# A change to a kernel

A Trainium2 kernel in raw Bass. Each change is traced through the code before it is run; then its result is given, and at the end why.

## The inputs

From the reference program:

~~~python
D_MODEL = 1024
BATCH = 1
SEQ = 256
DEPTH = 2
D_FF = 2816
CHUNK = 128
A_GROUPS = 4
A_GROUP_CH = 128
A_HALF = A_GROUPS * A_GROUP_CH
N_HEADS = 8
HEAD_DIM = 64
ATT_W = N_HEADS * HEAD_DIM
IDX_HEADS = 8
IDX_DIM = 64
TOPK_MAX = 256
Q_BLOCK = 128
ROPE_THETA = 10000.0
EPS = 1e-6
SPLIT_SIZES = (A_HALF, A_HALF, ATT_W, ATT_W, ATT_W, IDX_HEADS * IDX_DIM, IDX_DIM, IDX_HEADS, D_MODEL, D_MODEL)
SPLIT_POINTS = tuple(int(v) for v in np.cumsum(SPLIT_SIZES)[:-1])
N_IN = int(sum(SPLIT_SIZES))
N_HEADS_2 = 4
BRANCH_WIDTH = N_HEADS_2 * HEAD_DIM
N_BRANCHES = 4
RMS_EPS = 1e-6
DSW_PATTERNS = ((128, 1), (512, 4), (2048, 16))
MLA_Q_RANK = 192
MLA_KV_RANK = 128
MLA_NOPE_DIM = 64
MLA_ROPE_DIM = 32
MLA_V_DIM = 64
NSA_CMP_BLOCK = 32
NSA_CMP_STRIDE = 16
NSA_CMP_HIDDEN = 128
NSA_SEL_BLOCK = 64
NSA_TOP_N = 16
NSA_WINDOW = 512
NSA_KV_DIM = 64
NSA_FORCE_SCORE = 1e9
N_ALIBI_HEADS = 8
D_IN = sum(w for _, w in IN_SPLITS)
_drawn_inputs = setup_inputs
def setup_inputs(seed=0):
    out = dict(first_inputs(seed))
    for name, value in second_inputs(seed + 1).items():
        if name != "x":
            out[name + "_2"] = value
    return out
def setup_inputs(seed=0):
    import zlib
    import numpy as np
    out = dict(_drawn_inputs(seed))
    spreads = {}
    factors = {'b_gate': 7.769,
     'gmlp_ln_g': 4.687,
     'gmlp_ln_b': 8.0,
     'mla_q_norm_2': 8.0,
     'mla_kv_norm_2': 7.045,
     'nsa_pos_2': 4.08,
     'nsa_b1_2': 8.0,
     'nsa_b2_2': 8.0,
     'b_merge_2': 8.0}
    for name, (base, spread) in spreads.items():
        noise = np.random.default_rng([zlib.crc32(name.encode()), seed]).standard_normal(out[name].shape)
        drawn = base * np.exp(spread * noise) if base else spread * noise
        out[name] = __import__('jax').numpy.asarray(drawn.astype(out[name].dtype))
    for name, factor in factors.items():
        out[name] = (out[name] * factor).astype(out[name].dtype)
    return out
~~~

## The kernel

This version passes the check below. Parts that the changes do not touch are left out, as marked.

~~~python
from contextlib import ExitStack
import numpy as np
import concourse.bass as bass
from concourse import mybir
ALU = mybir.AluOpType
ACT = mybir.ActivationFunctionType
AX = mybir.AxisListType
F32 = mybir.dt.float32
F16 = mybir.dt.float16
BF16 = mybir.dt.bfloat16
P = 128
D = 1024
T = 256
TT = T // P
DEPTH = 2
DK = D // P
FF = 2816
FK = FF // P
EPS = 1e-6
NEG = -1e30
TAKEN = -3e38
PACK = 384
HD = 64
BW = 256
TOPK = 64
NCMP = 15
# ... lines 27 to 30 left out
STAGES = ("F0", "A0", "F1", "F2", "A1", "F3", "B0", "B1", "N2")
# ... lines 32 to 36 left out
STREAMS = {s: 2 if s == "B0" else 1 for s in STAGES}
RAW_BANK = (5, 7)
ROOT_BANK = (6, 4)
# ... lines 40 to 147 left out
def half_keys(s):
    return ([(s, n, 2) for n in range(HEAD[s])] + [(s, n, t) for t in range(TT) for n in range(HEAD[s], DK)])
def half_of(s, n, t):
    return (s, n, 2 if n < HEAD[s] else t)
def span(t):
    return slice(0, T) if t == 2 else slice(t * P, t * P + P)
# ... lines 154 to 156 left out
    at, out = 0, {}
# ... lines 158 to 176 left out
    def by(self, key):
        assert self.keys[self.n] == key, (self.sem.name, self.keys[self.n], key)
        self.n += 1
        return self.sem
    def at(self, key):
        return self.sem, self.count[key]
# ... lines 183 to 189 left out
def build(nc, x_in, w_in, par_in, gm_in, const_in, out):
    ctx = ExitStack()
    with ctx:
        def sb(name, shape, dtype=F32):
            return ctx.enter_context(nc.sbuf_tensor(name, shape, dtype))
        def signal(name, keys):
            return Signal(nc, ctx, name, keys)
# ... lines 197 to 199 left out
        xT = sb("xT", [P, DK, T])
# ... lines 201 to 205 left out
        small_eps = sb("small_eps", [P, TT])
        rcol_n = sb("rcol_n", [P, 2, TT])
        half_bias = sb("half_bias", [P, DEPTH * 6 * DK])
        ones = sb("ones", [P, P])
        eps = sb("eps", [P, 2])
        sq = sb("sq", [P, 2, T])
        acc = sb("acc", [P, T])
        diag = sb("diag", [P, T])
        rcol = sb("rcol", [P, 2, TT])
        WORK = 21200
        work = sb("work", [P, WORK])
        ps = ctx.enter_context(nc.psum_tensor("ps", [P, 8, 512], F32))
# ... lines 218 to 233 left out
        def param(name):
            a, b = PAR[name]
            return par[:, a:b]
# ... lines 237 to 294 left out
        rope_b2, _ = area(e, 4, T)
        cmp_pT, e = area(e, 4, T)
        outs, _ = area(0, DK, T)
        sq_n, e = area(16384, 2, T)
        acc_n, _ = area(e, T)
        x_landed = [ctx.enter_context(nc.semaphore(f"x_landed{i}")) for i in range(4)]
        par_landed = ctx.enter_context(nc.semaphore("par_landed"))
        ident_landed = ctx.enter_context(nc.semaphore("ident_landed"))
        con_landed = ctx.enter_context(nc.semaphore("con_landed"))
        gm_landed = ctx.enter_context(nc.semaphore("gm_landed"))
        slot_landed = [ctx.enter_context(nc.semaphore(f"slot{j}_landed")) for j in range(SLOTS)]
        written = ctx.enter_context(nc.semaphore("written"))
        def chunk_landed(c):
            return slot_landed[c % SLOTS], 16 * (c // SLOTS + 1)
        norms = STAGES
        split = signal("split", [(c, h) for c in range(NCHUNK) if SPLIT[c] for h in range(2) if SIZE[c] > HALF * h])
        done = signal("done", tile_order())
        chunk_done = signal("chunk_done", [c for c in range(NCHUNK) if LAST[c][1]])
        x_done = signal("x_done", [k for s in STAGES[1:] for k in half_keys(s)])
        half_done = signal("half_done", [(s, n) for s in STAGES[:-1] for n in range(HEAD[after(s)], DK)])
# ... lines 315 to 321 stand in the diff
        rooted = signal("rooted", by_half)
        inverted = signal("inverted", by_half)
        diag_made = signal("diag_made", by_half)
        spread = signal("spread", by_half)
        inverted_n = signal("inverted_n", ["N1"])
        diag_n = signal("diag_n", ["N1"])
        spread_n = signal("spread_n", ["N1"])
        x_normed = signal("x_normed", range(DK))
        inner = [s for s in norms if s != "N2"]
        normed = signal("normed", [(s, k, t) for s in inner for t in range(TT) for k in range(DK)])
        high = signal("high", [(s, k, t) for s in inner for t in range(TT) for k in range(DK)])
        low = signal("low", [(s, k, t) for s in inner for t in range(TT) for k in range(DK)])
        last_out = signal("last_out", range(DK))
        silu_done = signal("silu_done", [(s, j) for s in FFNS for j in range(FK)])
        hid_raw = signal("hid_raw", [(s, j) for s in FFNS for j in range(FK)])
        hid_high = signal("hid_high", [(s, j) for s in FFNS for j in range(FK)])
        hid_low = signal("hid_low", [(s, j) for s in FFNS for j in range(FK)])
        mixers = [s for s in STAGES if s in MIX_A + MIX_B]
        roped = {s: ROPED_A if s in MIX_A else ROPED_B for s in mixers}
        cos_done = signal("cos_done", [(s,) + r for s in mixers for r in roped[s]])
# ... lines 342 to 381 left out
        cmp_exps = signal("cmp_exps", MIX_B)
        cmp_probs = signal("cmp_probs", MIX_B)
        cmp_turned = signal("cmp_turned", MIX_B)
        cmp_copied = signal("cmp_copied", MIX_B)
        cmp_mixed = signal("cmp_mixed", MIX_B)
        stick_scores = signal("stick_scores", MIX_B)
        stick_z = signal("stick_z", MIX_B)
        stick_ln = signal("stick_ln", MIX_B)
        stick_sp = signal("stick_sp", MIX_B)
        stick_sums = signal("stick_sums", MIX_B)
        stick_exponent = signal("stick_exponent", MIX_B)
        stick_probs = signal("stick_probs", MIX_B)
        stick_mixed = signal("stick_mixed", MIX_B)
        merge_tanh = signal("merge_tanh", [(s, br, n) for s in MIX_B for br in range(4) for n in range(DK)])
        merged = signal("merged", [(s, br, n) for s in MIX_B for br in range(3) for n in range(DK)])
        def taken(s, tile):
            by_dve = ROPED_A if s in MIX_A else BY_DVE_B
            return (taken_dve if tile in by_dve else taken_act).at((s,) + tile)
        def layer(s):
# ... lines 401 to 406 stand in the diff
            return v.rearrange("p (o m) -> p o m", o=1).to_broadcast([P, n, v.shape[-1]])
        with nc.Block() as block:
            @block.sync
            def _(sp):
                def chunk(c):
                    if c >= SLOTS:
                        end, runs_on = LAST[c - SLOTS]
                        sp.wait_ge(*(chunk_done.at(c - SLOTS) if runs_on else done.at(end)))
                    sp.dma_start(ring[:, c % SLOTS, 0:SIZE[c]], w_in[:, START[c]:START[c + 1]]
                                 ).then_inc(slot_landed[c % SLOTS], 16)
                for i in range(4):
                    sp.dma_start(xT[:, 2 * i:2 * i + 2, :], x_in[:, 2 * i:2 * i + 2, :]).then_inc(x_landed[i], 16)
                for c in range(NCHUNK):
                    if c == 3:
                        sp.dma_start(con[:, P:NCONST], const_in[:, P:NCONST]).then_inc(con_landed, 16)
                    if c == SLOTS:
                        sp.dma_start(gm[:, :], gm_in[0]).then_inc(gm_landed, 16)
                    if c == PLACE["F2", "gate", 8][0][0]:
                        sp.wait_ge(*done.at(("A0", "out", DK - 1)))
# ... lines 426 to 443 left out
            def _(pe):
                seen = set()
                def weights(c, a, b):
                    for h in range(a // HALF, (b - 1) // HALF + 1):
                        if (c, h) not in seen:
                            seen.add((c, h))
# ... lines 450 to 453 left out
                def step(bank, key, k, kt, rhs, m=P, ends=True):
# ... lines 455 to 459 left out
                    mm = nc.tensor.matmul(bank, w_low[:, slot, a:a + m], rhs(k, 0), start=False, stop=(k == kt - 1))
                    if ends and k == kt - 1:
                        mm.then_inc(done.by(key), 1)
                    elif ends and PLACE[key][k + 1][0] != c:
                        mm.then_inc(chunk_done.by(c), 1)
                    return mm
                def tile(bank, key, kt, rhs, m=P):
                    for k in range(kt):
                        step(bank, key, k, kt, rhs, m)
                def tile_tok(bank, key, piece, t, n):
                    for k in range(DK):
                        c, a = PLACE[piece][k]
                        weights(c, a, a + n)
                        slot, at_rest = c % SLOTS, (lambda part: hP[:, k, part, t * P:t * P + P])
                        nc.tensor.matmul(bank, at_rest(0), w_high[:, slot, a:a + n], start=(k == 0), stop=False)
                        nc.tensor.matmul(bank, at_rest(0), w_low[:, slot, a:a + n], start=False, stop=False)
                        mm = nc.tensor.matmul(bank, at_rest(1), w_high[:, slot, a:a + n], start=False, stop=(k == DK - 1))
                    mm.then_inc(done.by(key), 1)
                def h_part(k, part):
                    return hP[:, k, part, :]
# ... lines 480 to 490 stand in the diff
                    nc.tensor.matmul(ps[:, ROOT_BANK[t], 0:P], ones[:, :], diag[:, span(t)], start=True, stop=True
                                     ).then_inc(spread.by((s, t)), 1)
                def first_tiles(s, keys):
                    for t in range(TT):
                        for k in range(DK):
                            pe.wait_ge(*low.at((s, k, t)))
                            for b, key in enumerate(keys):
                                behind = FIRST_LAG[b] if s == "F0" and t == 0 else 0
                                for j in range(k - behind, k - behind + 1 if k < DK - 1 else DK):
                                    if j >= 0:
                                        step(ps[:, b, span(t)], key, j, DK, lambda k, part: hP[:, k, part, span(t)], ends=(t == 1))
                            if s != "F0" and t == 0 and k == 1:
                                norm_sums(s, 1)
                            if s != "F0" and t == 0 and k == 4:
                                norm_spread(s, 1)
                def last_tiles(s, kind, kt, rhs, sums_at, spread_at):
                    nxt = after(s)
                    for n in range(HEAD[nxt], DK):
                        for k in range(kt):
                            mm = step(ps[:, n, 0:P], (s, kind, n), k, kt, lambda k, part: rhs(k, part)[:, 0:P], ends=False)
                        mm.then_inc(half_done.by((s, n)), 1)
                    i = 0
                    for n in range(HEAD[nxt], DK):
                        pe.wait_ge(*x_done.at(half_of(nxt, LATE_BANK[n], 0)))
                        for k in range(kt):
                            step(ps[:, LATE_BANK[n], 0:P], (s, kind, n), k, kt, lambda k, part: rhs(k, part)[:, P:T])
                            i += 1
                            if i == sums_at:
                                norm_sums(nxt, 0)
                            if i == spread_at:
                                norm_spread(nxt, 0)
# ... lines 522 to 545 left out
                def scores(s, u, q, k):
                    for h in range(0, 4, 2):
                        for i in range(2):
                            nc.tensor.matmul(ps[:, 4 + h + i, 0:P], q(h + i)[:, 0:P], k(h + i)[:, 0:P], start=True, stop=True)
                        for i in range(2):
                            mm = nc.tensor.matmul(ps[:, 4 + h + i, P:PACK], q(h + i)[:, P:T], k(h + i)[:, 0:T],
                                                  start=True, stop=True)
                    mm.then_inc(scores_ready.by((s, u)), 1)
                def turn(s, u):
                    pe.wait_ge(*probs_ready.at((s, u)))
                    for h in range(4):
                        for a in range(0, PACK, P):
                            mm = nc.tensor.transpose(ps[:, 4 + h, a:a + P], probs[:, h, a:a + P], const("ident"))
                    mm.then_inc(turned.by((s, u)), 1)
                def mix_values(v):
                    for h in range(4):
                        o = HD * (h % 2)
                        nc.tensor.matmul(ps[o:o + HD, 4 + h // 2, 0:T], v(0, h), probsT[:, h, 0:T], start=True, stop=False)
                        mm = nc.tensor.matmul(ps[o:o + HD, 4 + h // 2, P:T], v(1, h), probsT[:, h, T:PACK],
                                              start=False, stop=True)
                    return mm
# ... lines 567 to 569 left out
                def mixer_a(s):
# ... lines 571 to 628 left out
                    for g in range(4):
                        for t in range(TT):
                            mm = nc.tensor.matmul(ps[:, 4 + g, t * P:t * P + P], va_tok[:, t, g * P:g * P + P],
                                                  gmlp("w_s")[:, g * P:g * P + P], start=True, stop=True)
                        mm.then_inc(tokens_mixed.by((s, g)), 1)
# ... lines 634 to 646 left out
                def mixer_b(s):
# ... lines 648 to 656 left out
                    def gemm(kind, n):
# ... lines 658 to 667 left out
                        elif kind == "lat":
                            for j in range(3):
                                pe.wait_ge(*lat_squared.at((s, j)))
                            for t in range(TT):
                                ts = slice(t * P, t * P + P)
                                nc.tensor.matmul(ps[:, b, t:t + 1], lat_sq[:, 0, ts], ones[:, 0:1], start=True, stop=False)
                                nc.tensor.matmul(ps[:, b, t:t + 1], lat_sq[0:HD, 1, ts], ones[0:HD, 0:1], start=False, stop=True)
                                mm = nc.tensor.matmul(ps[:, b, 2 + t:3 + t], lat_sq[:, 2, ts], ones[:, 0:1], start=True, stop=True)
                            mm.then_inc(done.by(end), 1)
                        elif kind == "rkv":
                            pe.wait_ge(*lat_spread.at(s))
                            nc.tensor.matmul(ps[:, b, 0:T], ones[:, :], diag[:, :], start=True, stop=True
# ... lines 680 to 698 left out
                        elif kind == "hid":
                            pe.wait_ge(*blk_low.at(s))
                            for k in range(16):
                                ks = slice(k * NCMP, (k + 1) * NCMP)
                                mm = parts(ps[:, b, 0:NCMP], (s, "w1", n), k, 0, P, lambda part: blkP[:, n, part, ks], k == 0, k == 15)
                            mm.then_inc(done.by(end), 1)
# ... lines 705 to 736 left out
                    if s == "B0":
                        pe.wait_ge(*diag_n.at("N1"))
                        nc.tensor.matmul(ps[:, 5, 0:T], ones[:, :], diag[:, :], start=True, stop=True).then_inc(spread_n.by("N1"), 1)
# ... lines 740 to 779 left out
                    for h in range(4):
                        for t in range(TT):
                            a = (h // 2 * TT + t) * NCMP
                            mm = nc.tensor.matmul(ps[:, 4 + h % 2, a:a + NCMP], head(c_qkT, 0, h)[:, t * P:t * P + P],
                                                  half(k_cmpT, h), start=True, stop=True)
                    mm.then_inc(cmp_scores.by(s), 1)
                    merge(0, 6)
                    pe.wait_ge(*cmp_probs.at(s))
                    for h in range(4):
                        for t in range(TT):
                            a = (h * TT + t) * NCMP
                            mm = nc.tensor.transpose(ps[0:NCMP, 6 + h // 2, (h % 2 * TT + t) * P:(h % 2 * TT + t + 1) * P],
                                                     cmp_p[:, a:a + NCMP], const("ident"))
                    mm.then_inc(cmp_turned.by(s), 1)
                    merge(0, 7)
                    pe.wait_ge(*cmp_copied.at(s))
                    for h in range(4):
                        o = HD * (h % 2)
                        mm = nc.tensor.matmul(ps[o:o + HD, 4 + h // 2, 0:T], v_cmp[0:NCMP, :], cmp_pT[0:NCMP, h, :],
                                              start=True, stop=True)
                    mm.then_inc(cmp_mixed.by(s), 1)
# ... lines 801 to 803 left out
                    for h in range(4):
                        q, k = head(d_qkT, 0, h), head(d_qkT, 2, h)
                        nc.tensor.matmul(ps[:, 4 + h, 0:T], k[:, 0:P], q, start=True, stop=True)
                        mm = nc.tensor.matmul(ps[:, 4 + h, T:PACK], k[:, P:T], q[:, P:T], start=True, stop=True)
                    mm.then_inc(stick_scores.by(s), 1)
# ... lines 809 to 811 left out
                    for h in range(4):
# ... lines 813 to 815 left out
                        mm = nc.tensor.matmul(ps[:, 4 + h, P:T], ones[:, :], sp_h[:, T:PACK], start=False, stop=True)
                    mm.then_inc(stick_sums.by(s), 1)
# ... lines 818 to 828 left out
                    if s in ("F0", "N2"):
                        for t in range(TT) if s == "F0" else (1,):
                            norm_sums(s, t)
                        for t in range(TT) if s == "F0" else (1,):
                            norm_spread(s, t)
                    if s in FFNS:
                        ffn(s)
                    elif s in MIX_A:
                        mixer_a(s)
                    elif s in MIX_B:
                        mixer_b(s)
            @block.scalar
            def _(act):
                own = Chain(nc, ctx, act, "act_chain")
                def square(s, n, t):
                    if s == "F0":
                        act.wait_ge(x_landed[n // 2], 16)
                    else:
                        act.wait_ge(*x_done.at((s, n, t)))
# ... lines 848 to 865 stand in the diff
                    else:
                        nc.scalar.activation(rcol[:, 0, t:t + 1], sums_x, ACT.Sqrt, scale=1.0 / D, bias=eps[:, 0:1]
                                             ).then_inc(rooted.by((s, t)), 1)
                def diagonal(s, t):
                    act.wait_ge(*inverted.at((s, t)))
                    nc.scalar.activation(diag[:, span(t)], const("ident"), ACT.Copy, scale=rcol[:, 1, t:t + 1]
                                         ).then_inc(diag_made.by((s, t)), 1)
                def high_part(s, k, t):
                    act.wait_ge(*normed.at((s, k, t)))
                    nc.scalar.activation(hP[:, k, 0, span(t)], ps[:, RAW_BANK[k % 2], 0:P], ACT.Copy
                                         ).then_inc(high.by((s, k, t)), 1)
                def first_norm(s):
                    for n in range(DK):
                        square(s, n, 2)
                    root(s, 0), root(s, 1)
                    act.wait_ge(ident_landed, 16)
                    diagonal(s, 0), diagonal(s, 1)
                    for t in range(TT):
                        for k in range(DK):
                            high_part(s, k, t)
                def norm(s):
                    nc.scalar.preload_act_table(ACT.Sqrt)
# ... lines 888 to 921 left out
                    if s == "B0":
                        act.wait_ge(*inverted_n.at("N1"))
                        for t in range(TT):
                            ins = nc.scalar.activation(diag[:, span(t)], const("ident"), ACT.Copy, scale=rcol_n[:, 1, t:t + 1])
# ... lines 926 to 935 left out
                def exps(s, u, scale=1.0):
                    act.wait_ge(*shifts_ready.at((s, u)))
                    for h in range(4):
                        for t, (a, b) in enumerate(HALVES):
                            ins = nc.scalar.activation(ps[:, 4 + h, a:b], ps[:, 4 + h, a:b], ACT.Exp,
                                                       scale=scale, bias=negmax[:, t, h:h + 1], accum_out=sums[:, t, h:h + 1])
# ... lines 942 to 948 left out
                def mixer_a(s):
# ... lines 950 to 957 left out
                    def take(kind, n):
                        b = BANK_A[kind, n]
                        act.wait_ge(*done.at((s, kind, n)))
                        if kind == "wi":
                            ins = nc.scalar.activation(wi_tok[:, n, :], ps[:, b, 0:8], ACT.Copy, scale=idx_scale)
# ... lines 963 to 969 left out
                        else:
                            g = n + DK * (kind == "gb")
                            at = 2 * DK * layer(s) + g
                            ins = nc.scalar.activation(tanh_g[:, g, :], ps[:, b, 0:T], ACT.Tanh, scale=0.5,
# ... lines 974 to 1010 left out
                    nc.scalar.activation(small[:, 20:22], small[:, 13:16:2], ACT.Sqrt, bias=eps[:, 0:1]
# ... lines 1012 to 1022 left out
                def mixer_b(s):
# ... lines 1024 to 1032 left out
                    def gate(kind, n):
# ... lines 1034 to 1037 left out
                        nc.scalar.activation(sig2[:, i % 4, :], ps[:, BANK_B[kind, n], 0:T], ACT.Tanh, scale=0.5
                                             ).then_inc(gate_tanh.by((s, kind, n)), 1)
                    def latent(j, kind, rows, dst):
                        b = BANK_B[kind, 0]
                        act.wait_ge(*done.at((s, kind, 0)))
                        nc.scalar.activation(lat_sq[0:rows, (0, 2, 1)[j], :], ps[0:rows, b, 0:T], ACT.Square
                                             ).then_inc(lat_squared.by((s, j)), 1)
                        nc.scalar.activation(dst, ps[0:rows, b, 0:T], ACT.Copy, scale=latent_gain(l, j, rows)
                                             ).then_inc(lat_high.by((s, j)), 1)
                    def take(kind, n):
# ... lines 1048 to 1059 left out
                        elif kind == "bv":
                            act.wait_ge(*lat_rooted.at(s))
                            ins = nc.scalar.activation(b_v[:, n, :], ps[:, b, 0:BW], ACT.Copy, scale=lat_r[:, 2 + n:3 + n])
                        elif kind == "rkv":
                            ins = nc.scalar.activation(kv_scale, src, ACT.Copy)
                        elif kind == "lat":
                            nc.scalar.activation(lat_std[:, 0:2], ps[:, b, 0:2], ACT.Sqrt, scale=0.5, bias=eps[:, 1:2])
                            ins = nc.scalar.activation(lat_std[:, 2:4], ps[:, b, 2:4], ACT.Sqrt, scale=1.0 / P, bias=eps[:, 0:1])
                        elif kind == "cvg":
                            nc.scalar.activation(c_g[:, n, :], ps[:, b, P:140], ACT.Tanh, scale=0.5
                                                 ).then_inc(cg_tanh.by((s, n)), 1)
                            ins = nc.scalar.activation(c_vg[:, n, :], ps[:, b, 0:P], ACT.Copy)
                        elif kind == "hid":
                            ins = nc.scalar.activation(cmp_hid[:, n, :], ps[:, b, 0:NCMP], ACT.Gelu_apprx_tanh,
                                                       bias=param("b1")[:, 2 * l + n:2 * l + n + 1])
                        elif kind == "kcmp":
                            ins = nc.scalar.activation(k_cmpT, ps[:, b, 0:NCMP], ACT.Identity, bias=param("b2_k")[:, l:l + 1])
# ... lines 1077 to 1081 left out
                    def merge(br, n):
# ... lines 1083 to 1092 left out
                        nc.scalar.activation(sig2[:, p % 4, :], ps[:, b, 0:T], ACT.Tanh, scale=0.5, bias=half_bias[:, at:at + 1]
# ... lines 1094 to 1101 left out
                    for t in range(TT):
                        ins = nc.scalar.activation(diag[:, t * P:t * P + P], const("ident"), ACT.Copy, scale=lat_r[:, 2 + t:3 + t])
# ... lines 1104 to 1147 left out
                    own.link(nc.scalar.activation(ps[:, 4:8, 0:PACK], ps[:, 4:8, 0:PACK], ACT.Exp, scale=-1.0))
# ... lines 1149 to 1160 left out
                            z_parts(s, n - 1, zP, 5 + 2 * ((n - 1) % 2))
                    z_parts(s, DK - 1, zP, 7)
                act.dma_start(par[:, :], par_in).then_inc(par_landed, 16)
                act.dma_start(con[:, 0:P], const_in[:, 0:P]).then_inc(ident_landed, 16)
                nc.scalar.preload_act_table(ACT.Sqrt)
                act.wait_ge(*set_up.at("memory"))
                for s in STAGES:
                    if s == "F0":
                        first_norm(s)
                    else:
                        norm(s)
                    if s in FFNS:
                        ffn(s)
                    elif s in MIX_A:
                        mixer_a(s)
                    elif s in MIX_B:
                        mixer_b(s)
            @block.vector
            def _(dve):
# ... lines 1180 to 1198 stand in the diff
                def scaled(s, k, t):
                    dve.wait_ge(*spread.at((s, t)))
                    g = (both_gains if s == "B0" else param("g_" + s))[:, k:k + 1]
                    x, r = xT[:, k, span(t)], ps[:, ROOT_BANK[t], 0:P]
                    if s == "N2":
                        ins = nc.vector.scalar_tensor_tensor(outs[:, k, span(t)], x, g, r, ALU.mult, ALU.mult)
                        if t == 1:
                            ins.then_inc(last_out.by(k), 1)
                        return
                    if k >= 2:
                        dve.wait_ge(*low.at((s, k - 2, t)))
                    elif t == 1:
                        dve.wait_ge(*low.at((s, k + 6, 0)))
                    nc.vector.scalar_tensor_tensor(ps[:, RAW_BANK[k % 2], 0:P], x, g, r, ALU.mult, ALU.mult
                                                   ).then_inc(normed.by((s, k, t)), 1)
                def low_part(s, k, t):
                    if s == "N2":
                        return
                    dve.wait_ge(*high.at((s, k, t)))
                    nc.vector.tensor_tensor(hP[:, k, 1, span(t)], ps[:, RAW_BANK[k % 2], 0:P], hP[:, k, 0, span(t)], ALU.subtract
                                            ).then_inc(low.by((s, k, t)), 1)
                def row_tiles(s, t):
                    scaled(s, 0, t)
                    for k in range(1, DK):
                        scaled(s, k, t)
                        low_part(s, k - 1, t)
                    low_part(s, DK - 1, t)
# ... lines 1226 to 1228 left out
                def update(s, kind, n, t, scale):
# ... lines 1230 to 1233 left out
                    b = LATE_BANK[n] if t == 1 else n
                    y = ps[:, b, 0:T] if t == 2 else ps[:, b, 0:P]
                    nc.vector.scalar_tensor_tensor(xT[:, n, span(t)], y, scale, xT[:, n, span(t)], ALU.mult, ALU.add
                                                   ).then_inc(x_done.by((after(s), n, t)), 1)
                def ffn(s):
                    for j in range(FK):
                        b = 2 * (j % 4) + 1
                        dve.wait_ge(*done.at((s, "up", j)))
                        dve.wait_ge(*silu_done.at((s, j)))
                        nc.vector.tensor_tensor(ps[:, b, 0:T], sig[:, j % 4, :], ps[:, b, 0:T], ALU.mult
                                                ).then_inc(hid_raw.by((s, j)), 1)
                        dve.wait_ge(*hid_high.at((s, j)))
                        nc.vector.tensor_tensor(hidden[:, j, 1, :], ps[:, b, 0:T], hidden[:, j, 0, :], ALU.subtract
                                                ).then_inc(hid_low.by((s, j)), 1)
                    nxt = after(s)
                    for n in range(6):
                        update(s, "down", n, 2, 0.5)
                        if n:
                            add_square(nxt, n, 2)
# ... lines 1253 to 1258 stand in the diff
                    add_square(nxt, 6, 1)
                    for k in range(1, 6):
                        scaled(nxt, k, 0)
                        low_part(nxt, k - 1, 0)
# ... lines 1263 to 1268 stand in the diff
                    row_tiles(nxt, 1)
                def updates_out(s, scale):
                    nxt = after(s)
                    for n in range(4):
                        update(s, "out", n, 2, scale)
                    for n in range(1, 4):
                        add_square(nxt, n, 2)
                    for n in range(4, 7):
# ... lines 1277 to 1282 stand in the diff
                    update(s, "out", 5, 1, scale)
                    add_square(nxt, 5, 1)
                    scaled(nxt, 0, 0)
                    update(s, "out", 6, 1, scale)
                    add_square(nxt, 6, 1)
                    for k in range(1, 3):
# ... lines 1289 to 1295 stand in the diff
                    for k in range(6, DK):
                        scaled(nxt, k, 0)
                        low_part(nxt, k - 1, 0)
                    low_part(nxt, DK - 1, 0)
                    row_tiles(nxt, 1)
                def rotate(s, t, rows, bank, cos, sin, product):
                    dve.wait_ge(*swapped.at((s,) + t))
                    nc.vector.tensor_tensor(product, ps[rows, bank, 0:T], cos, ALU.mult).then_inc(cos_done.by((s,) + t), 1)
                    nc.vector.tensor_tensor(ps[rows, bank, T:2 * T], ps[rows, bank, T:2 * T], sin, ALU.mult
                                            ).then_inc(turned_done.by((s,) + t), 1)
                    dve.wait_ge(*cos_done.at((s,) + t))
                    dve.wait_ge(*turned_done.at((s,) + t))
                def biggest(s, u):
                    p = ps[:, 4:8, 0:PACK]
                    nc.vector.reduce_max(negmax[:, 0, :], p[:, :, 0:P], AX.X, negate=True)
                    nc.vector.reduce_max(negmax[:, 1, :], p[:, :, P:PACK], AX.X, negate=True).then_inc(shifts_ready.by((s, u)), 1)
                def shifts(s, u, scale, bias):
                    p = ps[:, 4:8, 0:PACK]
                    dve.wait_ge(*scores_ready.at((s, u)))
                    chain.link(nc.vector.scalar_tensor_tensor(p, p, scale, bias, ALU.mult, ALU.add))
# ... lines 1316 to 1328 left out
                def mixer_a(s):
                    def rope(kind, n):
                        r, b = ROPED_A.index((kind, n)) % 4, BANK_A[kind, n]
                        rotate(s, (kind, n), slice(0, P), b, const("cos64"), const("sin64"), rope_a[:, r, :])
                        nc.vector.tensor_tensor(rot[:, ROT[kind] + n, :], ps[:, b, T:2 * T], rope_a[:, r, :], ALU.add
                                                ).then_inc(taken_dve.by((s, kind, n)), 1)
                    def head_score(h):
                        dve.wait_ge(*relu_done.at((s, h)))
                        for t, (a, b) in enumerate(HALVES):
# ... lines 1338 to 1341 left out
                            nc.vector.scalar_tensor_tensor(
                                (score if h == 7 else ps[:, 7, :])[:, a:b], relu[:, h % 4, a:b], wi_tok[:, t, h:h + 1],
                                (ps[:, 7, :] if h else const("causal"))[:, a:b], ALU.mult, ALU.add
# ... lines 1345 to 1355 left out
                    def shifts_a(u):
# ... lines 1357 to 1359 left out
                        chain.link(nc.vector.scalar_tensor_tensor(p, wide(keyset, 4), -NEG, p, ALU.mult, ALU.add))
# ... lines 1361 to 1399 left out
                    for t in range(TT):
# ... lines 1401 to 1404 left out
                        nc.vector.tensor_tensor(v, v, gmlp("ln_b"), ALU.add).then_inc(v_normed.by((s, t)), 1)
                        if t == 0:
                            y_parts(1)
                    for g in range(4):
                        dve.wait_ge(*tokens_mixed.at((s, g)))
                        m = ps[:, 4 + g, 0:T].rearrange("p (c t) -> p c t", c=TT)
                        chain.link(nc.vector.tensor_tensor(m, m, wide(gmlp("b_s")[:, g * P:g * P + P], TT), ALU.add))
# ... lines 1412 to 1416 left out
                    for n in range(DK):
# ... lines 1418 to 1420 left out
                        nc.vector.scalar_tensor_tensor(ps[:, b, 0:T], tanh_g[:, n, :], 1.0, ps[:, b, 0:T], ALU.add, ALU.mult)
                        dve.wait_ge(*done.at((s, "pb", n)))
                        dve.wait_ge(*taken(s, ("gb", n)))
                        chain.link(nc.vector.scalar_tensor_tensor(gated[:, n % 2, :], tanh_g[:, DK + n, :], 1.0,
                                                                  ps[:, b + 1, 0:T], ALU.add, ALU.mult))
                        nc.vector.tensor_tensor(ps[:, b, 0:T], gated[:, n % 2, :], ps[:, b, 0:T], ALU.add
# ... lines 1427 to 1431 left out
                def mixer_b(s):
                    l = layer(s)
                    cos32, sin32 = const("cos32")[HD:P, :], const("sin32")[HD:P, :]
                    scale = HD ** -0.5
# ... lines 1436 to 1442 left out
                    def rope(h):
                        b = BANK_B["bq", h]
                        rotate(s, ("bq", h), slice(HD, P), b, cos32, sin32, rope_b2[HD:P, h, :])
                        nc.vector.tensor_tensor(b_qT[HD:P, h, :], ps[HD:P, b, T:2 * T], rope_b2[HD:P, h, :], ALU.add
                                                ).then_inc(taken_dve.by((s, "bq", h)), 1)
                    def gate(kind, n):
                        i, b = GATES_B.index((kind, n)), BANK_B[kind, n]
                        dve.wait_ge(*gate_tanh.at((s, kind, n)))
                        nc.vector.scalar_tensor_tensor(gateT[:, 2 * "abcd".index(kind[0]) + n, :], sig2[:, i % 4, :], 1.0,
                                                       ps[:, b, 0:T], ALU.add, ALU.mult).then_inc(taken_dve.by((s, kind, n)), 1)
                    def blocks():
# ... lines 1454 to 1456 left out
                        for n in range(2):
                            r = slice(HD * n, HD * n + HD)
                            src = ps[r, b, 0:T].rearrange("p (n k) -> p k n", k=16)
                            for odd in range(2):
                                pos = param("pos")[r, 32 * l + odd:32 * l + 32:2].rearrange("p (k o) -> p k o", o=1)
                                for later in range(2):
                                    ks = slice(8 * later, 8 * later + 8)
                                    ins = nc.vector.tensor_tensor(
                                        by_pair[HD * odd:HD * odd + HD, n, ks, :], src[:, odd::2, later:later + NCMP],
                                        pos[:, ks, :].to_broadcast([HD, 8, NCMP]), ALU.add)
# ... lines 1467 to 1476 left out
                    def merge(br, n):
# ... lines 1478 to 1481 left out
                        ins = nc.vector.scalar_tensor_tensor(ps[:, b, 0:T] if br else z2[:, n, :], sig2[:, p % 4, :], 1.0,
                                                             ps[:, b, 0:T], ALU.add, ALU.mult)
# ... lines 1484 to 1488 left out
                        ins = nc.vector.tensor_tensor(z2[:, n, :] if br < 3 else ps[:, b, 0:T], z2[:, n, :], ps[:, b, 0:T], ALU.add)
# ... lines 1490 to 1502 left out
                    if s == "B0":
# ... lines 1504 to 1506 left out
                        for k in range(DK):
                            nc.vector.scalar_tensor_tensor(xT[:, k, :], xT[:, k, :], param("g_N1")[:, k:k + 1], ps[:, 5, 0:T],
# ... lines 1509 to 1519 left out
                    nc.vector.tensor_tensor(b_kT[HD:P, :, :], four(ps[HD:P, b, T:2 * T]), four(rope_b2[HD:P, 3, :]), ALU.add
# ... lines 1521 to 1523 left out
                    shifts(s, "a", scale, alibi_a)
# ... lines 1525 to 1527 left out
                    chain.link(nc.vector.tensor_scalar(c_g, c_g, 1.0, 0.5, ALU.add, ALU.mult))
# ... lines 1529 to 1532 left out
                    shifts(s, "s", scale, alibi_c)
# ... lines 1534 to 1549 left out
                    shifts(s, "w", scale, alibi_c)
# ... lines 1551 to 1555 left out
                    nc.vector.tensor_tensor(y_sum, ps[:, 4:6, 0:T], y_sum, ALU.add).then_inc(mixed_taken.by((s, "w")), 1)
                    gate("dg", 1)
                    dve.wait_ge(*scores_ready.at((s, "b")))
                    for t, (a, e) in enumerate(HALVES):
                        ins = nc.vector.scalar_tensor_tensor(ps[:, 4:8, a:e], ps[:, 4:8, a:e], lat_r[:, t:t + 1],
                                                             wide(causal[:, a:e], 4), ALU.mult, ALU.add)
# ... lines 1562 to 1564 left out
                    nc.vector.tensor_tensor(v_cmp[0:NCMP, :], ps[0:NCMP, BANK_B["vcmp", 0], 0:HD],
                                            param("b2_v")[0:NCMP, HD * l:HD * l + HD], ALU.add
# ... lines 1567 to 1576 left out
                    for odd in range(2):
                        ins = nc.vector.scalar_tensor_tensor(
                            cp[:, odd::2, :], ps[:, 4 + odd, 0:4 * NCMP].rearrange("p (h n) -> p h n", h=2), scale,
                            al[:, odd::2, :], ALU.mult, ALU.add)
# ... lines 1581 to 1583 left out
                    nc.vector.tensor_tensor(c8, c8, over_blocks(cmp_m), ALU.add).then_inc(cmp_shifted.by(s), 1)
# ... lines 1585 to 1594 left out
                    chain.link(nc.vector.tensor_tensor(ps[:, 4:6, 0:T], ps[:, 4:6, 0:T], y_sum, ALU.add))
# ... lines 1596 to 1599 left out
                    chain.link(nc.vector.scalar_tensor_tensor(probs, ps[:, 4:8, 0:PACK], scale, before, ALU.mult, ALU.add))
                    nc.vector.scalar_tensor_tensor(ps[:, 4:8, 0:PACK], probs, -1.0, probs, ALU.mult, ALU.max).then_inc(stick_z.by(s), 1)
                    merge(1, 2), merge(1, 3), merge(1, 4)
                    dve.wait_ge(*stick_ln.at(s))
                    nc.vector.scalar_tensor_tensor(stick_log, probs, 0.0, ps[:, 4:8, 0:PACK], ALU.max, ALU.add
                                                   ).then_inc(stick_sp.by(s), 1)
                    merge(1, 5), merge(1, 6), merge(1, 7)
                    dve.wait_ge(*stick_sums.at(s))
                    nc.vector.tensor_tensor(ps[:, 4:8, 0:PACK], probs, ps[:, 4:8, 0:PACK], ALU.subtract
                                            ).then_inc(stick_exponent.by(s), 1)
                    merge(2, 0), merge(2, 1), merge(2, 2)
                    dve.wait_ge(*stick_mixed.at(s))
                    gated_y(3)
                    y_parts(3)
                    for p in range(19, 24):
                        merge(p // DK, p % DK)
                    for n in range(DK):
                        merge(3, n)
                        z_parts(n)
                    updates_out(s, 0.25)
# ... lines 1620 to 1626 stand in the diff
                a = PAR["b_gate"][0]
                nc.vector.tensor_scalar(half_bias[:, :], par[:, a:a + DEPTH * 6 * DK], 0.5, None, ALU.mult
                                        ).then_inc(halved.by("bias"), 1)
                dve.wait_ge(ident_landed, 16)
                for s in STAGES:
                    if s == "F0":
                        first_norm(s)
                    if s == "A0":
                        dve.wait_ge(con_landed, 16)
                    if s in FFNS:
                        ffn(s)
                    elif s in MIX_A:
                        mixer_a(s)
                    elif s in MIX_B:
                        mixer_b(s)
def rope_tables(half, apart):
    if half == HD // 2:
        inv = np.float32(10000.0) ** (-np.arange(0, 2 * half, 2, dtype=np.float32) / np.float32(2 * half))
    else:
# ... lines 1646 to 1648 left out
    cos, sin = np.ones((2 * apart, T)), np.zeros((2 * apart, T))
    cos[:half], cos[apart:apart + half], sin[:half], sin[apart:apart + half] = c, c, -s, s
    return np.tile(cos, (P // (2 * apart), 1)), np.tile(sin, (P // (2 * apart), 1))
def constants():
# ... lines 1653 to 1677 left out
    put("before", np.where(np.concatenate([strict, np.ones((P, P)), strict], axis=1) > 0, 0.0, NEG))
# ... lines 1679 to 1697 left out
    s, w, at = MIX_A[l], a["w_in"][l], 0
# ... lines 1699 to 1713 left out
    w, at, cols = a["w_in_2"][l], 0, {}
# ... lines 1715 to 1754 left out
        for k, (c, at) in enumerate(PLACE[key]):
# ... lines 1756 to 1772 left out
def kernel(**inputs):
# ... lines 1774 to 1786 left out
    return got.transpose(1, 0, 2).reshape(D, T).T.reshape(1, T, D)
~~~

## The check

Each version is built for the chip and then run in the instruction-level simulator with its race detector on. The run must end, and the outputs must be finite and agree with the reference within bounds. A version can fail by a data race, a semaphore race, a deadlock, NaN or inf, wrong values, a read of memory that it has not written, or a refusal by the build. The simulator fills memory that was never written with NaN and refuses most reads of bytes that still belong to an earlier tile.

## Change 1, to the kernel above

~~~diff
--- before.py
+++ after.py
@@ -315,7 +315,7 @@
         set_up = signal("set_up", ["memory"])
         halved = signal("halved", ["bias"])
         squared = signal("squared", [k + (i,) for s in norms for k in half_keys(s) for i in range(STREAMS[s])])
-        summed = signal("summed", [k + (i,) for s in norms for k in half_keys(s) if 0 < k[1] < DK - 1 for i in range(STREAMS[s])])
+        summed = signal("summed", [k + (i,) for s in norms for k in half_keys(s) if k[1] > 0 for i in range(STREAMS[s])])
         by_half = [(s, t) for s in norms for t in range(TT)]
         stat_done = signal("stat_done", by_half)
         offset = signal("offset", [("B0", t) for t in range(TT)])
@@ -401,6 +401,10 @@
             return int(s[1])
         def latent_gain(l, j, rows):
             return param("g_kv")[:, l:l + 1] if j == 1 else param("g_q")[0:rows, 2 * l + j // 2:2 * l + j // 2 + 1]
+        def last_square(s, t, i):
+            if t == 2:
+                return ps[:, ROOT_BANK[0], T:2 * T]
+            return ps[:, ROOT_BANK[t], T + P * i:T + P * i + P]
         def head(v, base, h):
             return v[HD * (h % 2):HD * (h % 2) + HD, base + h // 2, :]
         def wide(v, n):
@@ -480,11 +484,9 @@
                 def norm_sums(s, t):
                     b = ROOT_BANK[t]
                     for i in range(STREAMS[s]):
-                        pe.wait_ge(*summed.at(half_of(s, DK - 2, t) + (i,)))
-                        pe.wait_ge(*squared.at(half_of(s, DK - 1, t) + (i,)))
-                        a, q = (acc, sq) if i == 0 else (acc_n, sq_n)
-                        nc.tensor.matmul(ps[:, b, T + i:T + i + 1], a[:, span(t)], ones[:, 0:1], start=True, stop=False)
-                        mm = nc.tensor.matmul(ps[:, b, T + i:T + i + 1], q[:, 1, span(t)], ones[:, 0:1], start=False, stop=True)
+                        pe.wait_ge(*summed.at(half_of(s, DK - 1, t) + (STREAMS[s] - 1,)))
+                        a = acc_n if i else acc
+                        mm = nc.tensor.matmul(ps[:, b, P + i:P + i + 1], a[:, span(t)], ones[:, 0:1], start=True, stop=True)
                     mm.then_inc(stat_done.by((s, t)), 1)
                 def norm_spread(s, t):
                     pe.wait_ge(*diag_made.at((s, t)))
@@ -848,18 +850,21 @@
                     for i in range(STREAMS[s]):
                         if n >= 3:
                             act.wait_ge(*summed.at(half_of(s, n - 2, t) + (i,)))
+                        if n == DK - 1:
+                            out = last_square(s, t, i)
+                        else:
+                            out = (sq_n if i else sq)[:, n % 2, span(t)] if n else ps[:, 0, i * T:i * T + T]
                         if i == 0:
-                            ins = nc.scalar.activation(sq[:, n % 2, span(t)] if n else ps[:, 0, 0:T], xT[:, n, span(t)], ACT.Square)
+                            ins = nc.scalar.activation(out, xT[:, n, span(t)], ACT.Square)
                         else:
-                            ins = nc.scalar.activation(sq_n[:, n % 2, span(t)] if n else ps[:, 0, T:2 * T], xT[:, n, span(t)],
-                                                       ACT.Square, scale=param("g_N1")[:, n:n + 1])
+                            ins = nc.scalar.activation(out, xT[:, n, span(t)], ACT.Square, scale=param("g_N1")[:, n:n + 1])
                         ins.then_inc(squared.by((s, n, t, i)), 1)
                 def root(s, t):
                     act.wait_ge(*stat_done.at((s, t)))
-                    sums_x = ps[:, ROOT_BANK[t], T:T + 1]
+                    sums_x = ps[:, ROOT_BANK[t], P:P + 1]
                     if s == "B0":
                         act.wait_ge(*offset.at((s, t)))
-                        nc.scalar.activation(rcol[:, 0, t:t + 1], ps[:, ROOT_BANK[t], T + 1:T + 2], ACT.Sqrt, scale=1.0 / D,
+                        nc.scalar.activation(rcol[:, 0, t:t + 1], ps[:, ROOT_BANK[t], P + 1:P + 2], ACT.Sqrt, scale=1.0 / D,
                                              bias=small_eps[:, t:t + 1])
                         nc.scalar.activation(rcol_n[:, 0, t:t + 1], sums_x, ACT.Sqrt, scale=1.0 / D, bias=eps[:, 0:1]
                                              ).then_inc(rooted.by((s, t)), 1)
@@ -1180,19 +1185,22 @@
                 chain = Chain(nc, ctx, dve, "dve_chain")
                 def add_square(s, n, t):
                     for i in range(STREAMS[s]):
-                        dve.wait_ge(*squared.at((s, n, t, i)))
+                        dve.wait_ge(*squared.at((s, n, t, STREAMS[s] - 1 if n == DK - 1 else i)))
                         if n == 1:
                             dve.wait_ge(*squared.at((s, 0, 2, i)))
                         else:
                             dve.wait_ge(*summed.at(half_of(s, n - 1, t) + (i,)))
                         a, q = (acc, sq) if i == 0 else (acc_n, sq_n)
                         so_far = ps[:, 0, i * T + span(t).start:i * T + span(t).stop]
-                        nc.vector.tensor_tensor(a[:, span(t)] if n == DK - 2 else so_far, q[:, n % 2, span(t)], so_far, ALU.add
-                                                ).then_inc(summed.by((s, n, t, i)), 1)
+                        if n < DK - 1:
+                            ins = nc.vector.tensor_tensor(a[:, span(t)] if n == DK - 2 else so_far, q[:, n % 2, span(t)], so_far, ALU.add)
+                        else:
+                            ins = nc.vector.tensor_tensor(a[:, span(t)], last_square(s, t, i), a[:, span(t)], ALU.add)
+                        ins.then_inc(summed.by((s, n, t, i)), 1)
                 def invert(s, t):
                     if s == "B0":
                         dve.wait_ge(*stat_done.at((s, t)))
-                        nc.vector.tensor_scalar(small_eps[:, t:t + 1], ps[:, ROOT_BANK[t], T:T + 1], EPS / D, EPS * EPS,
+                        nc.vector.tensor_scalar(small_eps[:, t:t + 1], ps[:, ROOT_BANK[t], P:P + 1], EPS / D, EPS * EPS,
                                                 ALU.mult, ALU.add).then_inc(offset.by((s, t)), 1)
                     dve.wait_ge(*rooted.at((s, t)))
                     nc.vector.reciprocal(rcol[:, 1, t:t + 1], rcol[:, 0, t:t + 1]).then_inc(inverted.by((s, t)), 1)
@@ -1253,6 +1261,7 @@
                     update(s, "down", 6, 0, 0.5)
                     add_square(nxt, 6, 0)
                     update(s, "down", 7, 0, 0.5)
+                    add_square(nxt, 7, 0)
                     invert(nxt, 0)
                     scaled(nxt, 0, 0)
                     update(s, "down", 6, 1, 0.5)
@@ -1263,6 +1272,7 @@
                     update(s, "down", 7, 1, 0.5)
                     scaled(nxt, 6, 0)
                     low_part(nxt, 5, 0)
+                    add_square(nxt, 7, 1)
                     scaled(nxt, 7, 0)
                     low_part(nxt, 6, 0), low_part(nxt, 7, 0)
                     invert(nxt, 1)
@@ -1277,6 +1287,7 @@
                         update(s, "out", n, 0, scale)
                         add_square(nxt, n, 0)
                     update(s, "out", 7, 0, scale)
+                    add_square(nxt, 7, 0)
                     update(s, "out", 4, 1, scale)
                     add_square(nxt, 4, 1)
                     invert(nxt, 0)
@@ -1289,7 +1300,10 @@
                         scaled(nxt, k, 0)
                         low_part(nxt, k - 1, 0)
                     update(s, "out", 7, 1, scale)
-                    for k in range(3, 6):
+                    scaled(nxt, 3, 0)
+                    low_part(nxt, 2, 0)
+                    add_square(nxt, 7, 1)
+                    for k in range(4, 6):
                         scaled(nxt, k, 0)
                         low_part(nxt, k - 1, 0)
                     invert(nxt, 1)
@@ -1620,7 +1634,7 @@
                 nc.vector.memset(ones[:, :], 1.0)
                 nc.vector.memset(eps[:, 0:1], EPS)
                 nc.vector.memset(eps[:, 1:2], 96 * EPS).then_inc(set_up.by("memory"), 1)
-                for n in range(1, DK - 1):
+                for n in range(1, DK):
                     add_square("F0", n, 2)
                 dve.wait_ge(par_landed, 16)
                 nc.vector.tensor_tensor(both_gains[:, :], param("g_N1"), param("g_B0"), ALU.mult)
~~~

### Trace

1. The hunks, in order.
 - `summed` keys: the filter becomes `k[1] > 0`, so tile 7 is included.
 - `last_square`: new PSUM view, in bank 6 (`ROOT_BANK[0]`) for t=2 or t=0, in bank 4 for t=1, columns 256 up.
 - `norm_sums`: one wait on `summed` of tile 7, one matmul per stream, result column 128+i instead of 256+i.
 - `square`: tile 7 writes `last_square` instead of `sq`/`sq_n`.
 - `root`: reads columns 128 and 129.
 - `add_square`: new wait and new add for n=7, into `acc`/`acc_n`.
 - `invert`: the B0 offset reads column 128.
 - `ffn`: `add_square(nxt, 7, 0)` and `(7, 1)` added.
 - `updates_out`: the same two added, with the k loop split.
 - F0 set-up: the loop becomes `range(1, DK)`.

2. Does the order of `summed.by` match the new keys? `half_keys` gives the (n,2) keys, then t=0 for n from HEAD to 7, then t=1. In `ffn`, n=1..5 go with t=2, then (6,0),(7,0),(6,1),(7,1), which is key order for HEAD 6. In `updates_out`: 1..3 with t=2, then (4,0),(5,0),(6,0),(7,0), then (4,1),(5,1),(6,1),(7,1). The first loop `for n in range(4, 7)` ends before (7,0). F0 runs 1..7 with t=2, which fits `norm_sums("F0", t)` through `half_of`. For B0 each call emits i=0 and then i=1, as the key list does. The assert in `by` holds.

3. Columns of `last_square`. For t=0 or 1, i=0 gives 256:384 and i=1 gives 384:512, the end of the 2 KiB bank. For t=2 the view is 256:512 and ignores i, but only F0 reaches tile 7 with t=2, and `STREAMS["F0"]` is 1. Sums sit at 128 and 129, and the spread matmul writes 0:128. None overlap.

4. Could ACT's tile-7 square meet another engine in bank 6 at t=0? In the ffn path PE wrote `ps[:, 6, 0:P]` for down tile 6, and `update(s, "down", 6, 0, 0.5)` read it. `square` waits for `x_done` of (7,0). DVE is a strict FIFO and increments `x_done` for (6,0) first, so that read has finished. PE then runs late tiles in `LATE_BANK`, whose values are left out. Bank 6 was already the sums and spread bank for t=0 during those tiles, read by `scaled(…,0)` on either side of `update(…, 7, 1, …)`. The spread occupies 0:128, the same columns a late tile would use, so a late tile there would already have destroyed it. That leaves no late tile in bank 6.

5. Bank 4 at t=1. A late tile may well use bank 4: four are needed for `out`, bank 0 holds running squares, 5 and 7 are RAW, 6 is root. ACT's square waits for `x_done` of (7,1), which follows every late `update` on DVE, each of which waits on `done` from PE. Next on PE comes `first_tiles`, with bank `b` from 0 upward. `norm_sums(s, 1)` and the spread already land in bank 4 inside that loop, with `start=True` on columns 0:128, so the first keys cannot extend to bank 4. No PE write meets the ACT write.

6. B0 has two streams in one bank: could DVE read stream 0 while ACT writes stream 1? The wait is `squared.at((s, n, t, STREAMS[s] - 1 if n == DK - 1 else i))`, so for n=7 even the i=0 add waits for the second write. That is needed, since the Trainium skill says engines collide by bank × quadrant and not by address. PE waits for `summed` of stream 1 before writing column 128, so both DVE reads of the bank have finished. After that `stat_done`, `offset`, `rooted`, `inverted` and `diag_made` order DVE, ACT and PE in turn.

7. Is the in-place add legal and ordered? `tensor_tensor(a, last_square, a, ADD)` has one PSUM input, one SBUF input and an SBUF output, all fp32. `a` was written by the n=6 add on the same engine; `dve.wait_ge(*summed.at(half_of(s, n - 1, t) + (i,)))` with n=7 waits for exactly that. PE reading `acc[:, 0:128]` for t=0 while DVE writes 128:256 is disjoint. The next stage overwrites `acc` long after `stat_done` has passed through ACT to `rooted`, which DVE waits on.

8. Reuse of `sq` slot 1 after its PE reader went. Its last reader is now DVE's n=5 add. The next stage's n=1 square follows ACT's `root`, which waits on `stat_done`, which followed `summed` of tile 7. Ordered. Within a stage, `if n >= 3` still waits for `summed` of n-2.

9. Could t=0 deadlock? DVE stands at `add_square(nxt, 7, 0)` waiting for ACT's `square(nxt,7,0)`. `squared.by` forces ACT to issue (7,0) before any t=1 square, and the high parts depend on `root(0)`, which itself needs this sum. The square needs `summed` of 5 and `x_done` of (7,0), both earlier on DVE. PE's `norm_sums(nxt, 0)` stalls in the late tiles, but DVE needs no late tile before this add. No cycle.

10. Could t=1 deadlock? In `updates_out` the order is `update 7,1`, `scaled(3,0)`, `low_part(2,0)`, `add_square(7,1)`, `scaled(4,0)`. ACT must issue `square(7,1)` before `high_part(4,0)`, and `root(1)` not before `high_part(2,0)`. In `ffn` the square must precede `high_part(7,0)` and `root(1)` must not precede `high_part(5,0)`. ACT's `norm` body is left out, so this order cannot be read. The printed side: `x_done` (7,1) is available before `scaled(3,0)` and `scaled(6,0)` respectively, and each new add sits one tile later, the spacing an ACT order following the updates would need. PE's stall at k==1 blocks nothing DVE needs there, because the t=0 spread is already made. In `updates_out`, `invert(nxt, 1)` comes after the add, so its chain can complete. No cycle is shown, though this remains the open place.

11. First tile and values. `add_square` with n=7 computes `so_far` but does not access it, so bank 0 may already belong to `first_tiles`; the n=6 add at t=1 precedes the first `low_part(…,0,0)` on DVE, so bank 0 is free by then. `acc` holds squares 0..6 plus square 7, and its product with `ones` gives the same sum in one matmul with `start=True`. The second stream's `start=True` clears bits, not data, so column 128 survives. `root` and `invert` both read the new columns.

12. N2: `norm_sums("N2", 1)` is called outside `first_tiles` and waits for (7,1), which `updates_out` adds. `low_part` returns early there, so DVE does not wait on `high`.

13. Weighing: no printed line yields a fault. The riskiest new access is the ACT write into bank 4 or 6, closed by `act.wait_ge(*x_done.at((s, n, t)))` against earlier users and by the `STREAMS[s] - 1` wait on the reading side. The remaining risk is a deadlock if the unseen ACT order squares (7,1) late. The forecast is a pass.

Verdict before the run: it passes the check (chance of passing: 85 in 100).

### Result

The version passed the check. It also gave the right result on a Trainium2 chip.

## Why change 1 passed

A near version failed with a data race:

~~~text
PsumBankConflict: PSUM bank conflict (core 0): DVE READ(ps) and the earlier Activation WRITE(ps) both use PSUM bank 6, partitions 0-31, and nothing orders them: the earlier instruction is Activation instruction #622 and engine DVE is only synchronized with Activation instructions through #621.
Prior Instruction I-19536 : ACT Activation wait:S[summed]>=66 out=[dt.float32@ps_set+3456:[[4096, 128], [1, 128]]] in=[dt.float32@xT_set+1792:[[2048, 128], [1, 128]], 0, dt.float32@par_set+79:[[380, 128], [1, 1]], 0] func=ActivationFunctionType.Square  update:S[squared]++1
[cut]
~~~

From that version to this one:

~~~diff
--- before.py
+++ after.py
@@ -485,5 +485,5 @@
                     b = ROOT_BANK[t]
                     for i in range(STREAMS[s]):
-                        pe.wait_ge(*summed.at(half_of(s, DK - 1, t) + (i,)))
+                        pe.wait_ge(*summed.at(half_of(s, DK - 1, t) + (STREAMS[s] - 1,)))
                         a = acc_n if i else acc
                         mm = nc.tensor.matmul(ps[:, b, P + i:P + i + 1], a[:, span(t)], ones[:, 0:1], start=True, stop=True)
@@ -1186,5 +1186,5 @@
                 def add_square(s, n, t):
                     for i in range(STREAMS[s]):
-                        dve.wait_ge(*squared.at((s, n, t, i)))
+                        dve.wait_ge(*squared.at((s, n, t, STREAMS[s] - 1 if n == DK - 1 else i)))
                         if n == 1:
                             dve.wait_ge(*squared.at((s, 0, 2, i)))
~~~

The likeliest place to break was the last square in stage B0. There `STREAMS` is 2, and `last_square` puts both streams' tile-7 squares in one bank: for t=0, bank 6 at columns 256:384 and 384:512.

The add for stream 0 reads only the first range, but the PSUM page says engines must be kept apart by bank × quadrant, whatever the address. That rule decides the case, and the message applies it. The line that obeys it is `dve.wait_ge(*squared.at((s, n, t, STREAMS[s] - 1 if n == DK - 1 else i)))`: for n=7 even the i=0 add waits for ACT's second write.

The near version waited on `squared.at((s, n, t, i))`. Its message names the ACT write at `ps_set+3456`. With 512 floats per bank, 3456 − 3072 = 384, which is stream 1 of tile 7 in bank 6. The scale at `par_set+79` fits the i=1 branch, the one with a scale column. DVE was synchronized "through #621", one instruction short of #622. The DVE read's own line is cut; it is likely the i=0 add.

In the earlier kernel the tile-7 squares went to SBUF, in `sq` and `sq_n`, so no PSUM bank was shared there.

The trace in hindsight. Step 6 decided it: it asked whether DVE could read stream 0 while ACT writes stream 1, and closed it with the `STREAMS[s] - 1` wait and the bank rule, which is what the near version's message shows.

Step 10 rested on the left-out body of ACT's `norm` and said so; the pass settles that no deadlock arises there. Steps 4 and 5 inferred `LATE_BANK` from neighbouring lines, and step 5's statement that each late `update` waits on `done` leans on left-out lines of `update`. The pass bears out their conclusion that no late tile collides, though the values stay unprinted.

To carry over. When a change moves several streams' results from SBUF into one PSUM bank, check that the first reader on another engine waits for the last write into that bank, not just for the write of its own columns.
